# A change to a kernel

A Trainium2 kernel in raw Bass. Each change is traced through the code before it is run; then its result is given, and at the end why.

## The inputs

From the reference program:

~~~python
D_MODEL = 1024
BATCH = 1
SEQ = 256
DEPTH = 4
N_MIXERS = 3
N_LAYERS_A = (DEPTH + 2) // 3
N_LAYERS_B = (DEPTH + 1) // 3
N_LAYERS_C = DEPTH // 3
HEAD_DIM = 64
ROT_DIM = HEAD_DIM // 4
ROPE_THETA = 500000.0
NORM_EPS = 1e-6
NEG_INF = -1e30
Q_BLOCK = 128
DIFF_HEADS = D_MODEL // (2 * HEAD_DIM)
DIFF_QK_WIDTH = DIFF_HEADS * 2 * HEAD_DIM
DIFF_V_DIM = 2 * HEAD_DIM
DIFF_SUBLN_EPS = 1e-5
MOBA_HEADS = D_MODEL // HEAD_DIM
MOBA_BLOCK = 256
MOBA_TOPK = 3
NSA_HEADS = D_MODEL // HEAD_DIM
NSA_GROUPS = NSA_HEADS // 4
NSA_REP = NSA_HEADS // NSA_GROUPS
NSA_Q_BLOCK = 64
CMP_LEN = 32
CMP_STRIDE = 16
CMP_HIDDEN = 4 * HEAD_DIM
SLC_BLOCK = 64
SLC_TOPK = 16
WINDOW = 512
FORCED_SCORE = 1e9
NSA_KV_WIDTH = NSA_GROUPS * HEAD_DIM
NSA_IN_WIDTH = NSA_HEADS * HEAD_DIM + 6 * NSA_KV_WIDTH + 3 * NSA_HEADS
D_FF = 2816
DEPTH_2 = 2
RET_HEADS = D_MODEL // 128
RET_QK_DIM = 64
RET_V_DIM = 128
RET_QK = RET_HEADS * RET_QK_DIM
RET_V = RET_HEADS * RET_V_DIM
CHUNK = 128
N_MOD = 6
def setup_inputs(seed=0):
    out = dict(first_inputs(seed))
    for name, value in second_inputs(seed + 1).items():
        if name != "x":
            out[name + "_2"] = value
    return out
def setup_inputs(seed=0):
    import zlib
    import numpy as np
    out = dict(_drawn_inputs(seed))
    spreads = {}
    factors = {'b_ada_2': 8.0, 'norm1_2': 8.0, 'pool_scale_2': 8.0, 'norm2_2': 8.0, 'final_norm_2': 2.869}
    for name, (base, spread) in spreads.items():
        noise = np.random.default_rng([zlib.crc32(name.encode()), seed]).standard_normal(out[name].shape)
        drawn = base * np.exp(spread * noise) if base else spread * noise
        out[name] = jnp.asarray(drawn.astype(out[name].dtype))
    for name, factor in factors.items():
        out[name] = (out[name] * factor).astype(out[name].dtype)
    return out
~~~

## The kernel

This version passes the check below. Parts that the changes do not touch are left out, as marked.

~~~python
import math
from contextlib import ExitStack
import numpy as np
import concourse.bass as bass
from concourse import mybir
F32 = mybir.dt.float32
F32R = mybir.dt.float32r
BF16 = mybir.dt.bfloat16
ALU = mybir.AluOpType
ACT = mybir.ActivationFunctionType
AX = mybir.AxisListType
P = 128
D = 1024
S = 256
# ... lines 15 to 20 left out
HW = TW // 2
NSPLIT = 6
# ... lines 23 to 26 left out
SCALE = 0.125
# ... lines 28 to 78 left out
NSA_BLOCKS = ((1024, 512), (1536, 512), (2048, 512), (0, 512), (2560, 48), (512, 512))
# ... lines 80 to 89 left out
        self.buf, self.turn, self.src, self.rows, self.free, self.after = i % 4, i // 4 + 1, src, rows, free, after
def build(nc, a, out, mods, turned, turned_qk):
    ctx = ExitStack()
    with ctx:
# ... lines 94 to 108 left out
        def sem(name):
            return ctx.enter_context(nc.semaphore(name))
        HI = [sb(f"HI{i}", [P, HW], F32R) for i in range(NSPLIT)]
# ... lines 112 to 117 left out
        H = sb("H", [P, 2, D])
        G = [sb(f"G{i}", [P, D]) for i in range(4)]
        M = sb("M", [P, 2, D])
# ... lines 121 to 131 left out
        ps = ctx.enter_context(nc.psum_tensor("ps", [P, 8, 512], F32))
# ... lines 133 to 137 left out
        steps = []
# ... lines 139 to 145 left out
        NK = len(steps)
        for st in steps:
# ... lines 148 to 161 left out
        def tile_rows(w, st, between=None, first=0):
# ... lines 163 to 167 left out
        def tile_cols(w, c0, nw, half, st, kind="w", what=None):
# ... lines 169 to 186 left out
        for st in steps:
# ... lines 188 to 204 left out
        for i, t in enumerate(plan):
            t.i, t.buf = i, i % NRAW
            landings[t.buf] += 16 * min(len(t.loads), 2)
            t.landed = landings[t.buf]
# ... lines 209 to 220 left out
        for st in steps:
            mine = [t.n0 for t in plan if t.step is st and t.kind == "w"]
# ... lines 223 to 225 left out
        s_g = [sem(f"s_g{i}") for i in range(4)]
# ... lines 227 to 233 left out
        s_mixw = sem("s_mixw")
        s_b = sem("s_b")
        s_mods = sem("s_mods")
        s_out = sem("s_out")
        s_hi = sem("s_hi")
        s_lo = sem("s_lo")
        s_used = sem("s_used")
        s_ada = sem("s_ada")
        s_adm = sem("s_adm")
        s_adt = sem("s_adt")
        s_adr = sem("s_adr")
        s_sel = sem("s_sel")
# ... lines 246 to 251 stand in the diff
        s_h = sem("s_h")
        s_u = sem("s_u")
        s_pv = sem("s_pv")
        s_rv = sem("s_rv")
        s_pw = sem("s_pw")
        s_m = sem("s_m")
        s_rg = sem("s_rg")
        s_fl = sem("s_fl")
        s_xh = sem("s_xh")
        s_xl = sem("s_xl")
        s_cp = sem("s_cp")
        s_sg = sem("s_sg")
# ... lines 264 to 341 left out
        bounds = []
# ... lines 343 to 378 left out
        def gains_for(b):
# ... lines 380 to 384 left out
            else:
                l = steps[b.k].i
                w, r = (("norm1_2", 0) if steps[b.k].kind == "mix2" else ("norm2_2", 3))
                ready = 16 * sum(len(x.ada) for x in steps[:b.k - 1])
# ... lines 389 to 404 left out
        for st in steps:
# ... lines 406 to 412 left out
        for st in steps:
# ... lines 414 to 508 left out
        for st in steps:
# ... lines 510 to 516 left out
        def stats_of(k, t):
            c = (k % 2) * 16 + 8 * t
            return [ST[:, c + j:c + j + 1] for j in range(8)]
        def part(x, h):
            return x[:, h * 512:(h + 1) * 512]
# ... lines 522 to 531 left out
        def root_of(st, t):
            b = bounds[st.k]
            return stats_of(st.k, t)[7], b.at["pw"] + b.na + t + 1
        def end_token(st, t):
            return (s_end0, st.k + 1) if t == 0 else (s_used, st.w1)
        def by_halves(st):
            return not bounds[st.k + 1].fold
        def half_token(st, t):
            return s_half, 2 * sum(by_halves(x) for x in steps[:st.k]) + t + 1
        block = ctx.enter_context(nc.Block())
        @block.sync
        def _(e):
            def rows_of_x(t):
                e.dma_start(H[:, t, :], a["x"][0, t * P:(t + 1) * P, :]).then_inc(s_h0[t], 16)
            def windows_of(st, h):
                if h == 0:
                    e.wait_ge(s_used, steps[st.k - 1].w1)
# ... lines 549 to 556 left out
                                w[st.j, 1, r0:r0 + 512, :].rearrange("(c p) n -> p c n", p=P)).then_inc(s_cw, 16)
            rows_of_x(0)
            for t in plan:
                if t.i >= NRAW:
                    old = plan[t.i - NRAW]
                    if old.kind == "w":
                        e.wait_ge(s_lo, old.n0 + 2)
                    else:
                        e.wait_ge(s_ada, 4 * old.n0 + 4)
                for n, (dst, src) in enumerate(t.loads):
                    first = t.i == 0 and n < 2
                    e.dma_start(dst(RAW[t.buf]), src).then_inc(s_first if first else s_raw[t.buf], 16)
                    if t.i == 0 and n == 1:
# ... lines 570 to 579 stand in the diff
                e.wait_ge(s_lo, n + 1)
                return n % NSPLIT
            def turn(dst, srcs):
                for c, v in enumerate(srcs):
                    i = e.transpose(dst[:, c * P:(c + 1) * P], v, ident)
                return i
            def flip(t, h, b, signal, rows=M):
                turn(ps[:, b, :], [rows[:, t, (4 * h + c) * P:(4 * h + c + 1) * P] for c in range(4)]).then_inc(signal, 1)
            def first_rows(k):
                b = bounds[k]
                for h in range(2):
                    if k == 0:
                        e.wait_ge(s_h0[0], 16)
                    else:
                        e.wait_ge(s_h, b.at["h"] + 1 + h)
                    flip(0, h, h, s_fl, H)
            def scaled_rows(b, t, h):
                e.wait_ge(s_m, b.at["m"] + 2 * t + 1 + h)
                flip(t, h, 4 * t + h, s_fl)
            def last_hook(st, k, t, chunks):
                if (k, t) == (chunks - 2, 1) and bounds[st.k + 1].fold:
                    first_rows(st.k + 1)
            def tokens_by(n, k2, t, b, nw, xh, xl):
                s = n % NSPLIT
                if xh is not None:
                    e.wait_ge(s_xh, xh)
                for c in range(2):
                    k = 2 * k2 + c
                    for q in (HI, LO):
                        e.matmul(ps[:, b + t, 0:nw], XH[:, k, t * P:(t + 1) * P], q[s][:, c * nw:(c + 1) * nw],
                                 start=(k == 0 and q is HI), stop=False)
                if xl is not None:
                    e.wait_ge(s_xl, xl)
                for c in range(2):
                    k = 2 * k2 + c
                    i = e.matmul(ps[:, b + t, 0:nw], XL[:, k, t * P:(t + 1) * P], HI[s][:, c * nw:(c + 1) * nw],
                                 start=False, stop=(k == 7))
                return i
            def first_block(st, nw):
                b = bounds[st.k]
                fl = b.at["fl"]
                def second_rows():
                    for h in range(2):
                        if st.k == 0:
                            e.wait_ge(s_h0[1], 16)
                        else:
                            e.wait_ge(s_h, b.at["h"] + 3 + h)
# ... lines 627 to 633 left out
                for k2 in range(4):
                    tokens_by(st.w0 + k2, k2, 1, 2, nw, fl + 3 + k2 // 2, fl + 3 + k2 // 2).then_inc(s_used, 1)
            def modulated_block(st, nw):
# ... lines 637 to 662 left out
                for k2 in range(2):
                    e.wait_ge(s_hi, st.w0 + 4 + k2 + 1)
                    s = (st.w0 + 4 + k2) % NSPLIT
                    for X in (XH, XL):
                        for c in range(2):
                            k = 2 * k2 + c
                            e.matmul(ps[:, 0, 0:nw], X[:, k, 0:P], HI[s][:, c * nw:(c + 1) * nw],
                                     start=(k == 0 and X is XH), stop=False)
# ... lines 671 to 677 left out
                for k2 in range(4):
                    lows(1, k2)
                    rests(1, k2).then_inc(s_used, 1)
            def block_begun(st, nw):
                for k2 in range(4):
                    w = st.w0 + 4 + k2
                    s = taken(w)
                    if k2 < 2:
                        for c in range(2):
                            e.matmul(ps[:, 0, 0:nw], XH[:, 2 * k2 + c, 0:P], LO[s][:, c * nw:(c + 1) * nw],
                                     start=False, stop=False)
                    else:
                        tokens_by(w, k2, 0, 0, nw, None, None)
                    tokens_by(w, k2, 1, 0, nw, None, None).then_inc(s_used, 1)
            def later_block(st, n, nw, between=None, b=None):
                if b is None:
                    b = 2 * ((n + 1) % 2)
                if n >= 2:
                    e.wait_ge(s_cp, st.c["cp"] + n - 1)
                for k2 in range(4):
                    if between is not None:
                        between(k2)
                    w = st.w0 + 4 * n + k2
                    taken(w)
                    for t in range(2):
                        i = tokens_by(w, k2, t, b, nw, None, None)
                    i.then_inc(s_used, 1)
            def rows_by(w, th, tl, chunks, groups, ready, hook, end0, halves=False, beside_last=None):
                def product(k, t, nh):
                    s = (w + k) % NSPLIT
                    for x, qs in ((th, (HI, LO)), (tl, (HI,))):
                        for q in qs:
                            i = e.matmul(ps[:, 4 + 2 * t + nh, :], x(k, t), q[s][:, nh * 512:nh * 512 + 512],
                                         start=(k == 0 and q is HI and x is th), stop=(k == chunks - 1 and x is tl))
                    return i
                k0 = 0
                for size in groups:
                    for t in range(2):
                        for k in range(k0, k0 + size):
                            if t == 0:
                                taken(w + k)
                            s = (w + k) % NSPLIT
                            ready(k, t)
                            if halves and k == chunks - 2:
                                hook(k, t)
                                if t == 0:
                                    taken(w + k + 1)
                                ready(k + 1, t)
                                for c in (k, k + 1):
                                    i = product(c, t, 0)
                                i.then_inc(s_half, 1)
                                for c in (k, k + 1):
                                    if t == 1 and c == k + 1 and beside_last is not None:
                                        beside_last()
                                    i = product(c, t, 1)
                                    if t == 1:
                                        i.then_inc(s_used, 1)
                                    elif c == k + 1:
                                        i.then_inc(end0, 1)
                                hook(k + 1, t)
                                break
                            for x, qs in ((th, (HI, LO)), (tl, (HI,))):
                                for q in qs:
                                    for nh in range(2):
                                        i = e.matmul(ps[:, 4 + 2 * t + nh, :], x(k, t), q[s][:, nh * 512:nh * 512 + 512],
                                                     start=(k == 0 and q is HI and x is th),
                                                     stop=(k == chunks - 1 and x is tl))
                            if t == 1:
                                i.then_inc(s_used, 1)
                            elif k == chunks - 1:
                                i.then_inc(end0, 1)
                            hook(k, t)
                    k0 += size
            def no_hook(k, t):
                pass
            def early_rows(st):
                b = bounds[st.k + 1]
                return (lambda: scaled_rows(b, 0, 0)) if b.mod and b.add == "gated" else None
            def ffn(st):
# ... lines 757 to 763 left out
                for jp in range(1 if st.fold else 2, JP):
# ... lines 765 to 767 left out
                    for k2 in range(4):
                        n = st.w0 + 4 * jp + k2
                        taken(n)
                        for t in range(2):
                            i = tokens_by(n, k2, t, b, 512, None, None)
                        i.then_inc(s_used, 1)
                def ready(k, t):
                    if t == 0 and k % 2 == 0:
                        e.wait_ge(s_al, c["al"] + k // 2 + 1)
                def hook(k, t):
                    last_hook(st, k, t, FC)
                    if t == 1 and k == ADA_SUMS and st.ada:
                        if c["adm"] == 0:
                            e.wait_ge(s_sel, 1)
                        e.wait_ge(s_adr, c["adm"] + 1)
                        e.wait_ge(s_af, c["af"] + JP - 1)
                        e.matmul(ps[0:48, 0, 0:32], ROW[:, 64:112], SEL[:, :], start=True, stop=True).then_inc(s_adm, 1)
                rows_by(st.w0 + 4 * JP, lambda k, t: AH[:, k, t * P:(t + 1) * P],
                        lambda k, t: AL[:, k, t * P:(t + 1) * P], FC, [1] * 18 + [4], ready, hook, s_end0,
                        by_halves(st), early_rows(st))
            def turned_block(st, q, srcs):
                if q >= 1:
                    e.wait_ge(s_tn, st.c["tn"] + 2 * q)
                turn(ps[:, 4, :], srcs[:4])
                turn(ps[:, 5, :], srcs[4:]).then_inc(s_tb, 1)
            def scores(st, i, q, k, decay=False, b=None):
                b = 2 * (i % 2) if b is None else b
                for j in range(2):
                    if decay:
                        ops = ((0, 256, k(j, 0, 128), q(j, 0, 256)), (256, 128, k(j, 128, 128), q(j, 128, 128)))
                    else:
                        ops = ((0, 128, q(j, 0, 128), k(j, 0, 128)), (128, 256, q(j, 128, 128), k(j, 0, 256)))
                    masked = not decay
                    for m, (c0, nw, x, y) in enumerate(ops):
                        o = e.matmul(ps[:, b + j, c0:c0 + nw], x, y, start=not (masked and m), stop=not masked,
                                     skip_group_check=masked)
                if masked:
# ... lines 805 to 807 left out
                    for j in range(2):
                        for c0 in (0, 256):
                            o = e.matmul(ps[:, b + j, c0:c0 + P], IB[:, :], MB[:, :], start=False, stop=True,
                                         skip_group_check=True)
                o.then_inc(s_sc, 1)
            def clock(n=4):
                for _ in range(n):
                    e.matmul(ps[:, 7, 0:384], ident, cst("mask"), start=True, stop=True)
            def probs_turned(st, i, nj):
# ... lines 817 to 819 left out
                for j in range(nj):
                    o = turn(ps[:, 4 + j, :], [SB[:, i % 3, j, c * P:(c + 1) * P] for c in range(3)])
# ... lines 822 to 838 left out
            def rows_of_outputs(st, w, hook, end0):
                def ready(k, t):
# ... lines 841 to 852 left out
            def pair_scores(st, i):
                QT, KT = st.t["QT"], st.t["KT"]
                scores(st, i, lambda j, c0, n: QT[64 * j:64 * j + 64, i, c0:c0 + n],
                       lambda j, c0, n: KT[64 * j:64 * j + 64, i, c0:c0 + n], False, bank_of(i))
            def softmax_attention(st):
# ... lines 858 to 887 left out
                def hook(k, t):
# ... lines 889 to 905 left out
            def nsa(st):
                c, x = st.c, st.t
                TM, QT, KSW, DT, E, HS, HK, HV, KC, VB, PC, PTC = (x[v] for v in (
# ... lines 909 to 962 left out
                def gates():
                    e.wait_ge(s_tn, c["tn"] + 8)
                    for k2 in range(4):
# ... lines 966 to 974 left out
                        i.then_inc(s_used, 1)
# ... lines 976 to 1085 left out
                def ready(k, t):
# ... lines 1087 to 1092 left out
                def hook(k, t):
# ... lines 1094 to 1099 left out
            def mix2(st):
                c, x = st.c, st.t
                QT, KT, VV, PI, PL, WG = (x[v] for v in ("QT", "KT", "VV", "PI", "PL", "WG"))
# ... lines 1103 to 1108 left out
                def bands():
                    e.wait_ge(s_cp, c["cp"] + 7)
                    e.wait_ge(s_ma, c["ma"] + 4)
                    for g in range(4):
                        band = st.bands[g // 2]
                        if g % 2 == 0:
                            e.wait_ge(s_g[band.buf], 16 * band.turn)
# ... lines 1116 to 1221 left out
        def _(e):
# ... lines 1223 to 1225 left out
            def split(upto):
                for n in range(made[0], min(upto, NS)):
                    t, h = split_of[n]
                    if t.i == 0:
                        e.wait_ge(s_raw[t.buf] if h else s_first, 32)
                    elif h == 0:
                        e.wait_ge(s_raw[t.buf], t.landed)
                    if n >= NSPLIT:
                        e.wait_ge(s_used, n - NSPLIT + 1)
                    g = gains_at(n)
                    if g is None:
                        e.activation(HI[n % NSPLIT][:, 0:t.width], RAW[t.buf][:, h * t.width:(h + 1) * t.width],
                                     ACT.Copy).then_inc(s_hi, 1)
# ... lines 1239 to 1247 left out
            def square(src, total, scale, signal):
                u = squares[0] % 2
                squares[0] += 1
                if squared[u] is not None:
                    e.wait_ge(*squared[u])
                signalled[signal.name] += 1
                squared[u] = (signal, signalled[signal.name])
                e.activation(JUNK[:, u * 512:u * 512 + src.shape[1]], src, ACT.Square, scale=scale,
                             accum_out=total).then_inc(signal, 1)
            def high(t, h, b, turned, n, signal):
                e.wait_ge(turned, n)
                e.activation(XH[:, 4 * h:4 * h + 4, t * P:(t + 1) * P], ps[:, b, :].rearrange("p (c n) -> p c n", n=P),
                             ACT.Copy).then_inc(signal, 1)
            def phase(st):
                if st.k > 0:
                    e.wait_ge(s_used, steps[st.k - 1].w1)
                    if steps[st.k - 1].ada:
                        e.wait_ge(s_mods, st.c["mods"])
            def output_half_squares(b, t, h):
                e.wait_ge(*(end_token if h else half_token)(steps[b.k - 1], t))
                square(ps[:, 4 + 2 * t + h, :], stats_of(b.k, t)[h], D ** -0.5, s_sq)
            def output_squares(b, t):
                s0, s1 = stats_of(b.k, t)[:2]
                e.wait_ge(*end_token(steps[b.k - 1], t))
                square(ps[:, 4 + 2 * t, :], s0, D ** -0.5, s_sq)
                e.wait_ge(s_y, b.at["y"] + 2 * t + 1)
                square(ps[:, 5 + 2 * t, :], s1, D ** -0.5, s_sq)
            def row_squares(b, t):
                for h, total in enumerate(stats_of(b.k, t)[4:6]):
                    if b.k == 0:
                        e.wait_ge(s_h0[t], 16)
                    else:
                        e.wait_ge(s_h, b.at["h"] + 2 * t + h + 1)
                    square(part(H[:, t, :], h), total, D ** -0.5, s_sq)
            def folded(b):
                w = steps[b.k].w0
                if b.add is not None:
                    output_squares(b, 0)
                    split(w + 4)
                for h in range(2):
                    high(0, h, h, s_fl, b.at["fl"] + h + 1, s_xh)
                if b.add is not None:
                    output_squares(b, 1)
                    split(w + 5)
                else:
                    split(4)
                row_squares(b, 0)
# ... lines 1295 to 1305 stand in the diff
                    for h in range(2):
                        output_half_squares(b, 0, h)
                    split(w + 3)
                row_squares(b, 0)
                if b.add == "normed":
                    output_half_squares(b, 1, 0)
                split(w + 4)
                if b.add == "normed":
                    output_half_squares(b, 1, 1)
                for h in range(2):
                    high(0, h, h, s_fl, b.at["fl"] + h + 1, s_xh)
                row_squares(b, 1)
                split(w + 6)
            def second_rows(st):
                b = bounds[st.k]
# ... lines 1321 to 1323 left out
                if st.fold:
                    row_squares(b, 1)
            def ffn(st):
# ... lines 1327 to 1329 left out
                def activations_high(jp):
                    g = c["af"] + jp
                    e.wait_ge(*fetched(g))
                    e.activation(AH[:, 2 * jp:2 * jp + 2, :].rearrange("p j (t q i) -> p (j t) q i", t=2, q=4),
                                 AX[:, g % 3, :].rearrange("p (q m i) -> p m q i", q=4, m=4), ACT.Copy).then_inc(s_ah, 1)
                for jp in range(JP):
# ... lines 1336 to 1344 left out
                    e.wait_ge(s_used, st.w0 + 4 * jp + 4)
                    if jp >= 2:
                        e.wait_ge(s_af, c["af"] + jp - 1)
                    if st.fold:
                        for t in range(2):
                            r, n = root_of(st, t)
                            e.wait_ge(s_pw, n)
# ... lines 1352 to 1359 left out
            def copy_out(st, n, dst, b, nw, func=ACT.Copy):
                e.wait_ge(s_used, st.w0 + 4 * n + 4)
                if st.fold:
                    for t in range(2):
                        r, at = root_of(st, t)
                        e.wait_ge(s_pw, at)
                        i = e.activation(dst[:, t], ps[:, b + t, 0:nw], func, scale=r)
                    i.then_inc(s_cp, 1)
                else:
                    e.activation(dst, ps[:, b:b + 2, 0:nw], func).then_inc(s_cp, 1)
            def turned_out(st, q, X, scale=1.0, b=4):
                e.wait_ge(s_tb, st.c["tb"] + q + 1)
                for t in range(2):
                    e.activation(X[:, :, t * P:(t + 1) * P], ps[:, b + t, :].rearrange("p (c n) -> p c n", n=P), ACT.Copy,
                                 scale=scale).then_inc(s_tn, 1)
            def exchanged_out(st, q, X, scale=1.0):
                AX = st.t["AX"]
                e.wait_ge(*fetched_qk(st, q))
                e.activation(X.rearrange("p m (t q i) -> p (m t) q i", t=2, q=4),
                             AX[:, q % 2 if st.kind != "mix2" else 0, :].rearrange("p (q m i) -> p m q i", q=4, m=8),
                             ACT.Copy, scale=scale).then_inc(s_qt, 1)
            def mask_made(st):
                e.activation(st.t["IB"][:, :], ident, ACT.Copy)
                e.activation(st.t["MB"][:, :], cst("mask")[:, 0:P], ACT.Copy).then_inc(s_mk, 1)
# ... lines 1384 to 1395 left out
            def probs(st, i, nj):
# ... lines 1397 to 1399 left out
                e.activation(st.t["PT"][:, i % 2, 0:nj, :], ps[:, 4:4 + nj, 0:384], ACT.Copy).then_inc(s_pt, 1)
# ... lines 1401 to 1407 left out
            def diff_or_moba(st):
# ... lines 1409 to 1413 left out
                for n in range(6):
# ... lines 1415 to 1425 left out
                    if n >= 2:
                        X, scale = (QT, SCALE) if n < 4 else (KT, 1.0)
# ... lines 1428 to 1445 left out
            def nsa(st):
                c, x = st.c, st.t
                TM, QT, KSW, XC, GS, HS, HK, HV, KC, PC, PTC, PT = (x[v] for v in (
# ... lines 1449 to 1452 left out
                def block_out(n):
                    c0, nw = NSA_BLOCKS[n]
# ... lines 1455 to 1472 left out
                e.wait_ge(s_used, st.w0 + 20)
                e.activation(x["GT"], ps[0:48, 4, 0:S], ACT.Copy).then_inc(s_gq, 1)
                split(st.w0 + 24)
                e.wait_ge(s_gf, 1)
                for t in range(2):
                    r, n = root_of(st, t)
                    e.wait_ge(s_pw, n)
# ... lines 1480 to 1482 left out
                for kv in range(2):
                    e.wait_ge(s_ht, kv + 1)
                    hid = ps[:, 6 + kv, 256:376].rearrange("p (m g n) -> p m g n", m=2, g=4)
                    if kv == 0:
                        e.activation(HK[:, :, :, 0:15], hid, ACT.Copy).then_inc(s_hc, 1)
# ... lines 1488 to 1503 left out
                def scores_copied(half):
                    e.wait_ge(s_cq, half + 1)
                    e.activation(x["CT"][:, half * S:half * S + S], ps[:, 6 + half, 0:S], ACT.Copy).then_inc(s_cr, 1)
# ... lines 1507 to 1519 left out
                def first_head(u):
# ... lines 1521 to 1523 left out
                    e.activation(PT[:, u % 2, 0, :], ps[:, 2 if u == 15 else 4, 0:384], ACT.Copy).then_inc(s_pt, 1)
                def pair_high(p):
                    e.wait_ge(s_co, c["co"] + p + 1)
                    e.activation(XH[:, p, :], ps[:, 6 + p % 2, 0:S], ACT.Copy).then_inc(s_oh, 1)
# ... lines 1528 to 1549 left out
            def mix2(st):
                c, x = st.c, st.t
                TQ, QT, KT, VV, GW, PI, GA, PL, PSC = (x[v] for v in ("TQ", "QT", "KT", "VV", "GW", "PI", "GA", "PL", "PSC"))
# ... lines 1553 to 1558 left out
                for n in range(11):
# ... lines 1560 to 1574 left out
                    elif n == 10:
                        split(st.w0 + 47)
                        e.wait_ge(s_used, st.w0 + 42)
                        for g in range(4):
                            e.wait_ge(s_pg, c["pg"] + 2 * (g // 2) + 2)
                            e.activation(XH[:, g, :], ps[:, 4 + g // 2, (g % 2) * S:(g % 2) * S + S], ACT.Copy,
                                         scale=PSC[:, g:g + 1]).then_inc(s_ph, 1)
# ... lines 1582 to 1599 left out
                e.wait_ge(s_used, st.w0 + 48)
# ... lines 1601 to 1614 left out
        def _(e):
            at = [0, 0]
            def split(upto):
                while at[0] < len(plan):
                    t = plan[at[0]]
                    if t.kind == "w":
# ... lines 1621 to 1625 left out
                        if g is None:
                            e.tensor_tensor(LO[n % NSPLIT][:, 0:w], RAW[t.buf][:, at[1] * w:(at[1] + 1) * w],
                                            HI[n % NSPLIT][:, 0:w].bitcast(F32), ALU.subtract).then_inc(s_lo, 1)
# ... lines 1629 to 1644 left out
            def ada_tile(t):
                q, half = t.what
                A = t.step.t["ACC"][:, q, :]
                if q == 0 and half == 0 and t.step.k > 0:
                    e.wait_ge(s_used, steps[t.step.k - 1].w1)
                if t.n0 == 0:
                    e.wait_ge(s_cs, 1)
                e.wait_ge(s_raw[t.buf], t.landed)
                for c in range(4):
                    kc = 4 * half + c
                    src = RAW[t.buf][:, c * 512:(c + 1) * 512]
                    if kc == 0:
                        e.tensor_scalar(A, src, CS[:, kc:kc + 1], None, ALU.mult).then_inc(s_ada, 1)
# ... lines 1658 to 1665 left out
            def phase(st):
                if st.k > 0:
                    e.wait_ge(s_used, steps[st.k - 1].w1)
                    if steps[st.k - 1].ada:
                        e.wait_ge(s_mods, st.c["mods"])
            def by_gain(b, t):
                s0, s1, v = stats_of(b.k, t)[:3]
                e.wait_ge(s_g[b.g1.buf], 16 * b.g1.turn)
                if by_halves(steps[b.k - 1]):
                    for h in range(2):
                        e.wait_ge(s_sq, b.f_sq[t] + h + 1)
                        if h == 1:
                            e.tensor_scalar(v, s0, s1, 1e-6, ALU.add, ALU.add).then_inc(s_v, 1)
                        e.scalar_tensor_tensor(out=part(M[:, t, :], h), in0=ps[:, 4 + 2 * t + h, :], scalar=b.coef,
                                               in1=part(G[b.g1.buf], h), op0=ALU.mult, op1=ALU.mult).then_inc(s_y, 1)
                    return
                e.wait_ge(*end_token(steps[b.k - 1], t))
                for h in (1, 0):
                    if h == 0:
                        e.wait_ge(s_sq, b.f_sq[t] + 1)
                    e.scalar_tensor_tensor(out=part(M[:, t, :], h), in0=ps[:, 4 + 2 * t + h, :], scalar=b.coef,
                                           in1=part(G[b.g1.buf], h), op0=ALU.mult, op1=ALU.mult).then_inc(s_y, 1)
                e.wait_ge(s_sq, b.f_sq[t] + 2)
                e.tensor_scalar(v, s0, s1, 1e-6, ALU.add, ALU.add).then_inc(s_v, 1)
            def added(b, t):
                r = stats_of(b.k, t)[3]
                e.wait_ge(s_y, b.at["y"] + 2 * t + 2)
                e.wait_ge(s_pw, b.f_pw[t])
                for h in range(2):
                    e.scalar_tensor_tensor(out=part(H[:, t, :], h), in0=part(M[:, t, :], h), scalar=r,
                                           in1=part(H[:, t, :], h), op0=ALU.mult, op1=ALU.add).then_inc(s_h, 1)
            def gated(b, t, h):
                if h == 0:
                    e.wait_ge(s_g[b.g1.buf], 16 * b.g1.turn)
                e.wait_ge(*(half_token if h == 0 else end_token)(steps[b.k - 1], t))
                e.tensor_tensor(part(M[:, t, :], h), ps[:, 4 + 2 * t + h, :], part(G[b.g1.buf], h), ALU.mult
                                ).then_inc(s_y, 1)
                e.wait_ge(s_y, b.at["y"] + 2 * t + h + 1)
                e.tensor_tensor(part(H[:, t, :], h), part(H[:, t, :], h), part(M[:, t, :], h), ALU.add).then_inc(s_h, 1)
            def mean_square(b, t):
                n0, n1, v2 = stats_of(b.k, t)[4:7]
                e.wait_ge(s_sq, b.h_sq[t])
                e.tensor_scalar(v2, n0, n1, 1e-6, ALU.add, ALU.add).then_inc(s_pv, 1)
            def weighted(b, t, h):
                e.wait_ge(s_h, b.at["h"] + 2 * t + h + 1)
                e.tensor_tensor(part(M[:, t, :], h), part(H[:, t, :], h), part(G[b.g.buf], h), ALU.mult
# ... lines 1712 to 1733 stand in the diff
                m = part(M[:, t, :], h)
                e.scalar_tensor_tensor(out=m, in0=m, scalar=stats_of(b.k, t)[7], in1=part(G[b.sh.buf], h),
                                       op0=ALU.mult, op1=ALU.add).then_inc(s_m, 1)
            def modulated(b):
                n, w = b.at, steps[b.k].w0
                def first_low(h):
                    low(0, h, h, s_xh, n["fl"] + h + 1, s_xl)
                e.wait_ge(s_g[b.g.buf], 16 * b.g.turn)
                e.wait_ge(s_g[b.sc.buf], 16 * b.sc.turn)
                e.scalar_tensor_tensor(out=G[b.g.buf][:, :], in0=G[b.sc.buf][:, :], scalar=1.0, in1=G[b.g.buf][:, :],
                                       op0=ALU.add, op1=ALU.mult).then_inc(s_rg, 1)
                if b.add == "normed":
                    by_gain(b, 0)
                    added(b, 0)
                else:
                    for h in range(2):
                        gated(b, 0, h)
                e.wait_ge(s_rg, n["rg"] + 1)
                weighted(b, 0, 0)
                mean_square(b, 0)
                weighted(b, 0, 1)
                e.wait_ge(s_g[b.sh.buf], 16 * b.sh.turn)
                for h in range(2):
                    shifted(b, 0, h)
                if b.add == "normed":
# ... lines 1759 to 1761 left out
                    weighted(b, 1, 0)
                    mean_square(b, 1)
                else:
                    for h in range(2):
                        gated(b, 1, h)
                    first_low(0)
                    mean_square(b, 1)
                    weighted(b, 1, 0)
                first_low(1)
                if b.add == "normed":
                    weighted(b, 1, 1)
                    shifted(b, 1, 0)
                else:
                    shifted(b, 1, 0)
                    weighted(b, 1, 1)
# ... lines 1777 to 1797 left out
            def ffn(st):
# ... lines 1799 to 1806 left out
                for jp in range(JP):
# ... lines 1808 to 1821 left out
                    else:
                        e.tensor_tensor(AF[:, i], SG[:, i], ps[:, b:b + 2, S:2 * S], ALU.mult).then_inc(s_af, 1)
# ... lines 1824 to 1831 left out
                if st.ada:
# ... lines 1833 to 1839 left out
                    e.tensor_reduce(ROW[:, 64:112], AX[:, :, :].rearrange("p a (b i) -> p (a b) i", i=32), mybir.AxisListType.X,
                                    ALU.add).then_inc(s_adr, 1)
# ... lines 1842 to 1845 left out
                    e.tensor_tensor(r, ps[0:48, 0, 0:32], r, ALU.add).then_inc(s_row, 1)
                split(st.w1 + 2)
            def rotate(st, n, v, half, cos, sin):
                nh = v.shape[2]
# ... lines 1850 to 1863 left out
                e.tensor_tensor(x2, R[2], R[3], ALU.add).then_inc(s_rt, 1)
# ... lines 1865 to 1877 left out
            def reciprocals(st, i):
                e.wait_ge(s_ex, st.c["ex"] + i + 1)
                e.reciprocal(st.t["RC"][:, i], st.t["SM"][:, i]).then_inc(s_rc, 1)
# ... lines 1881 to 1893 left out
            def diff(st):
# ... lines 1895 to 1901 left out
                e.tensor_scalar(SGN[:, :], SGN[:, :], 1.0 - linit, None, ALU.mult).then_inc(s_sgn, 1)
                e.tensor_tensor(LM[:, 0:4:2, :], LM[:, 0:4:2, :], LM[:, 1:4:2, :], ALU.mult).then_inc(s_lam, 1)
                e.wait_ge(s_lam, c["lam"] + 1)
                e.tensor_reduce(LS[:, 0:2], LM[:, 0:4:2, :], AX.X, ALU.add).then_inc(s_lam, 1)
# ... lines 1906 to 1911 left out
                e.tensor_scalar(LS[:, 5:6], LS[:, 4:5], -linit, None, ALU.add).then_inc(s_lam, 1)
                e.wait_ge(s_sgn, c["sgn"] + 1)
                def difference(i):
# ... lines 1915 to 1918 left out
                    e.scalar_tensor_tensor(out=CF[:, i], in0=SM[:, i, :, 0], scalar=LS[:, 5:6], in1=RC[:, i, :, 1],
                                           op0=ALU.mult, op1=ALU.mult).then_inc(s_cf, 1)
                    e.wait_ge(s_cf, c["cf"] + i + 1)
                    X = SB[:, i % 3]
# ... lines 1923 to 1926 left out
                def in_place(i):
                    r = ST[:, 36 + 6 * i:38 + 6 * i]
                    e.wait_ge(s_er, c["er"] + i + 1)
                    e.tensor_tensor(r, r, RC[:, i, :, 0], ALU.mult).then_inc(s_ef, 1)
# ... lines 1931 to 1951 left out
            def moba(st):
# ... lines 1953 to 1956 left out
                def in_place(i):
                    e.wait_ge(s_rc, c["rc"] + i + 1)
                    e.wait_ge(s_mix, c["mix"] + i + 1)
                    e.tensor_tensor(M[:, :, i * P:(i + 1) * P].rearrange("p t (h d) -> p t h d", d=64),
                                    ps[:, 6 + i % 2, 0:256].rearrange("p (t h d) -> p t h d", t=2, d=64),
                                    RC[:, i].unsqueeze(3).to_broadcast([P, 2, 2, 64]), ALU.mult).then_inc(s_o, 1)
# ... lines 1963 to 1976 left out
            def nsa(st):
# ... lines 1978 to 1987 left out
                def weights(u):
# ... lines 1989 to 1993 left out
                    e.tensor_tensor(CG[:, u], RC[:, u], GS[:, :, h0:h0 + 2, 1 + u % 2], ALU.mult).then_inc(s_cg, 1)
                    e.wait_ge(s_cg, c["cg"] + u + 1)
                    v = SB[:, u % 3, 0, 0:P]
                    e.tensor_scalar(v, v, CG[:, u, 0, 0:1], None, ALU.mult).then_inc(s_d0, 1)
# ... lines 1998 to 2010 left out
                for kv in range(2):
                    e.wait_ge(s_tn, c["tn"] + 2 * kv + 2)
                    for odd in range(2):
                        hs = slice(64 * odd, 64 * odd + 64)
                        for w in range(2):
# ... lines 2016 to 2019 left out
                            e.tensor_tensor(E[hs, kv, 8 * w:8 * w + 8], src, pos, ALU.add).then_inc(s_e, 1)
# ... lines 2021 to 2026 left out
                e.tensor_scalar(GS[:, :, :, :], GS[:, :, :, :], 1.0, None, ALU.add).then_inc(s_gs, 1)
                e.wait_ge(s_gs, 2)
                e.reciprocal(GS[:, :, :, :], GS[:, :, :, :]).then_inc(s_gs, 1)
# ... lines 2030 to 2037 left out
                for g in range(4):
                    e.tensor_tensor(VB[:, g], ps[:, 7, g * 64:(g + 1) * 64].unsqueeze(1).to_broadcast([P, 4, 64]),
                                    cst("bmask").unsqueeze(2).to_broadcast([P, 4, 64]), ALU.mult).then_inc(s_vb, 1)
                def masked(h):
# ... lines 2042 to 2045 left out
                    e.tensor_tensor(pc, ps[:, 6 + h, 0:S].rearrange("p (t h n) -> p t h n", t=2, n=16)[:, :, :, 0:15], cm,
                                    ALU.add).then_inc(s_cm, 1)
# ... lines 2048 to 2053 left out
                def compressed_weights(h):
                    pc, sc, cc = PC[:, :, 8 * h:8 * h + 8, 0:15], SC[:, :, 8 * h:8 * h + 8], CC[:, :, 8 * h:8 * h + 8]
                    e.wait_ge(s_ce, h + 1)
                    e.tensor_reduce(sc, pc, AX.X, ALU.add).then_inc(s_cm, 1)
                    e.wait_ge(s_cm, 6 * h + 4)
                    e.reciprocal(cc, sc).then_inc(s_cm, 1)
                    e.wait_ge(s_cm, 6 * h + 5)
                    e.tensor_tensor(cc, cc, GS[:, :, 8 * h:8 * h + 8, 0], ALU.mult).then_inc(s_cg2, 1)
                    e.wait_ge(s_cg2, h + 1)
                    e.tensor_tensor(pc, pc, cc.unsqueeze(3).to_broadcast([P, 2, 8, 15]), ALU.mult).then_inc(s_cm, 1)
# ... lines 2064 to 2097 left out
            def mix2(st):
                c, x = st.c, st.t
                TQ, SB, DEC, PSC, GW, GA = (x[v] for v in ("TQ", "SB", "DEC", "PSC", "GW", "GA"))
# ... lines 2101 to 2110 left out
                def in_place(i):
# ... lines 2112 to 2115 left out
                    for q in range(4):
                        t, h = q // 2, 2 * i + q % 2
                        e.scalar_tensor_tensor(out=M[:, t, h * P:(h + 1) * P], in0=ps[:, 4 + i % 2, q * P:(q + 1) * P],
                                               scalar=r[:, q:q + 1], in1=GW[:, t, h * P:(h + 1) * P],
                                               op0=ALU.mult, op1=ALU.mult).then_inc(s_o, 1)
# ... lines 2121 to 2163 left out
                def gated(t):
                    if t == 0:
                        e.wait_ge(s_pd, c["pd"] + 2)
                        e.wait_ge(s_pe0, c["pe0"] + 2)
                    else:
                        e.wait_ge(s_used, st.w0 + 56)
                    for h in range(2):
                        m = part(M[:, t, :], h)
                        e.tensor_tensor(m, GA[:, t, h * 512:(h + 1) * 512], ps[:, 4 + 2 * t + h, :], ALU.mult
                                        ).then_inc(s_gt, 1)
                        e.wait_ge(s_gt, c["gt"] + 2 * t + h + 1)
                        e.tensor_tensor(m, m, GA[:, t, D + h * 512:D + (h + 1) * 512], ALU.add).then_inc(s_gm, 1)
# ... lines 2176 to 2192 left out
        def _(e):
# ... lines 2194 to 2216 left out
            def modulated(b):
                if b.add == "normed":
                    for t in range(2):
# ... lines 2220 to 2222 left out
                        v2, r2 = stats_of(b.k, t)[6:8]
# ... lines 2224 to 2226 left out
                for t in range(2):
                    v2, r2 = stats_of(b.k, t)[6:8]
                    e.wait_ge(s_pv, b.at["pv"] + t + 1)
                    root(r2, v2)
            def folded(b):
                if b.add is not None:
                    for t in range(2):
                        _, _, v, r, _, _, _, _ = stats_of(b.k, t)
                        e.wait_ge(s_v, b.at["v"] + t + 1)
                        root(r, v)
                for t in range(2):
                    _, _, _, _, n0, n1, v2, r2 = stats_of(b.k, t)
# ... lines 2239 to 2373 left out
~~~

## The check

Each version is built for the chip and then run in the instruction-level simulator with its race detector on. The run must end, and the outputs must be finite and agree with the reference within bounds. A version can fail by a data race, a semaphore race, a deadlock, NaN or inf, wrong values, a read of memory that it has not written, or a refusal by the build. The simulator fills memory that was never written with NaN and refuses most reads of bytes that still belong to an earlier tile.

## Change 1, to the kernel above

~~~diff
--- before.py
+++ after.py
@@ -246,6 +246,7 @@
         s_row = sem("s_row")
         s_end0 = sem("s_end0")
         s_half = sem("s_half")
+        s_scaled = sem("s_scaled")
         s_sq = sem("s_sq")
         s_y = sem("s_y")
         s_v = sem("s_v")
@@ -570,10 +571,11 @@
                         rows_of_x(1)
                 if t.kind == "w" and t.step.kind == "nsa" and t.n0 - t.step.w0 in (12, 22):
                     windows_of(t.step, (t.n0 - t.step.w0) // 20)
-            for t in range(2):
-                e.wait_ge(s_m, bounds[NK].at["m"] + 2 * t + 2)
-                e.dma_start(out[0, t * P:(t + 1) * P, :], M[:, t, :]).then_inc(s_out, 16)
-            e.wait_ge(s_out, 32)
+            e.wait_ge(s_m, bounds[NK].at["m"] + 2)
+            e.dma_start(out[0, 0:P, :], M[:, 0, :]).then_inc(s_out, 16)
+            e.wait_ge(s_m, bounds[NK].at["m"] + 3)
+            e.dma_start(out[0, P:S, 512:D], M[:, 1, 512:D]).then_inc(s_out, 16)
+            e.wait_ge(s_out, 48)
         @block.tensor
         def _(e):
             def taken(n):
@@ -1295,11 +1297,19 @@
             def output_rows(b):
                 e.wait_ge(s_const, 2)
                 e.activation(stats_of(b.k, 1)[7], ONE[:, :], ACT.Sqrt)
-                for t in range(2):
-                    row_squares(b, t)
-                    r2 = stats_of(b.k, t)[7]
-                    e.wait_ge(s_rv, t + 1)
-                    e.activation(r2, r2, ACT.Sqrt).then_inc(s_pw, 1)
+                row_squares(b, 0)
+                r2 = stats_of(b.k, 0)[7]
+                e.wait_ge(s_rv, 1)
+                e.activation(r2, r2, ACT.Sqrt).then_inc(s_pw, 1)
+                row_squares(b, 1)
+                r2 = stats_of(b.k, 1)[7]
+                e.wait_ge(s_rv, 2)
+                e.activation(r2, r2, ACT.Sqrt).then_inc(s_pw, 1)
+                e.wait_ge(s_u, b.at["u"] + 3)
+                e.wait_ge(s_pw, b.h_pw[1])
+                e.activation(M[:, 1, 0:512], M[:, 1, 0:512], ACT.Copy, scale=r2).then_inc(s_scaled, 1)
+                e.wait_ge(s_scaled, 1)
+                e.dma_start(out[0, P:S, 0:512], M[:, 1, 0:512]).then_inc(s_out, 16)
             def modulated(b):
                 w = steps[b.k].w0
                 if b.add == "normed":
@@ -1712,22 +1722,31 @@
                                 ).then_inc(s_u, 1)
             def output_rows(b):
                 n = b.at
-                for t in range(2):
-                    v2, r2 = stats_of(b.k, t)[6:8]
-                    for h in range(2):
-                        gated(b, t, h)
-                    if t == 0:
-                        e.wait_ge(s_g[b.g.buf], 16 * b.g.turn)
-                    weighted(b, t, 0)
-                    mean_square(b, t)
-                    weighted(b, t, 1)
-                    e.wait_ge(s_pv, n["pv"] + t + 1)
-                    e.reciprocal(r2, v2).then_inc(s_rv, 1)
-                    e.wait_ge(s_pw, b.h_pw[t])
-                    for h in range(2):
-                        e.wait_ge(s_u, n["u"] + 2 * t + h + 1)
-                        m = part(M[:, t, :], h)
-                        e.tensor_scalar(m, m, r2, None, ALU.mult).then_inc(s_m, 1)
+                v2, r2 = stats_of(b.k, 0)[6:8]
+                for h in range(2):
+                    gated(b, 0, h)
+                e.wait_ge(s_g[b.g.buf], 16 * b.g.turn)
+                weighted(b, 0, 0)
+                mean_square(b, 0)
+                weighted(b, 0, 1)
+                e.wait_ge(s_pv, n["pv"] + 1)
+                e.reciprocal(r2, v2).then_inc(s_rv, 1)
+                e.wait_ge(s_pw, b.h_pw[0])
+                for h in range(2):
+                    e.wait_ge(s_u, n["u"] + h + 1)
+                    m = part(M[:, 0, :], h)
+                    e.tensor_scalar(m, m, r2, None, ALU.mult).then_inc(s_m, 1)
+                v2, r2 = stats_of(b.k, 1)[6:8]
+                for h in range(2):
+                    gated(b, 1, h)
+                weighted(b, 1, 0)
+                mean_square(b, 1)
+                e.wait_ge(s_pv, n["pv"] + 2)
+                e.reciprocal(r2, v2).then_inc(s_rv, 1)
+                e.wait_ge(s_pw, b.h_pw[1])
+                e.wait_ge(s_h, n["h"] + 4)
+                e.scalar_tensor_tensor(out=M[:, 1, 512:D], in0=H[:, 1, 512:D], scalar=r2, in1=G[b.g.buf][:, 512:D],
+                                       op0=ALU.mult, op1=ALU.mult).then_inc(s_m, 1)
             def shifted(b, t, h):
                 e.wait_ge(s_pw, b.h_pw[t])
                 e.wait_ge(s_u, b.at["u"] + 2 * t + h + 1)
~~~

### Trace

1. The diff, hunk by hunk.
   - Semaphores: `s_scaled` is added.
   - Sync queue: the two row stores of `out` (each waiting `s_m`) become a store of rows 0..127 after `s_m >= m+2`, a store of rows 128..255, columns 512..1023, after `s_m >= m+3`, and a last wait `s_out >= 48`.
   - Scalar `output_rows`: the loop is unrolled. After the second Sqrt come waits on `s_u` and `s_pw`, an ACT Copy scaling `M[:,1,0:512]` in place, a wait on `s_scaled`, and a DMA of that half.
   - Vector `output_rows`: the loop is unrolled. For t=1, `weighted(b,1,1)` is gone, and one `scalar_tensor_tensor` forms H·r2·G into `M[:,1,512:D]`.

2. Counts on `s_m`. For t=0 the vector loop gives 2 increments, so m+2 means both halves of `M[:,0]` are scaled. For t=1 one increment gives m+3. Before the change there were 4. `output_rows` serves `bounds[NK]`, the last bound, so no later `at["m"]` should depend on the total. The sync waits of m+2 and m+3 match.

3. Counts on `s_u`. `weighted` ends in `.then_inc(s_u, 1)`. It runs as (0,0), (0,1), (1,0), giving u+1, u+2, u+3. The scalar wait is `b.at["u"] + 3`, met by (1,0), the half that scalar then reads. The vector waits for t=0 are u+1 and u+2. Nothing printed waits for u+4.

4. Counts on `s_out`. Three DMAs add 16 each, so the total is 48. The Trainium skill's DMA page warns that several DMAs in flight on one semaphore make an intermediate value meaningless. Here only the full 48 is awaited, so all three must have landed. Could two queues incrementing one semaphore be a semaphore race? The increments are from sync and scalar DMAs, and the single wait equals the sum of all increments, so no subset can meet it. The earlier code likewise had two in flight with one wait on the total. If other `s_out` users existed, the earlier wait of 32 would have counted them; it equalled exactly the two stores.

5. Scalar queue waits. `row_squares(b,1)` waits `s_h >= h+3` and h+4 and squares H in halves. The Sqrt on r2 waits `s_rv >= 2`. Vector issues the second reciprocal after `mean_square(b,1)`, which waits `s_sq >= h_sq[1]`, from scalar's squares. No circle: scalar's squares need `gated(b,1,h)`, which vector issues before `mean_square`. Scalar's first Sqrt waits `s_rv >= 1`, from vector t=0, which waits on row_squares(b,0). Then vector waits `h_pw[0]`, met by the first Sqrt. Then `s_pw >= h_pw[1]` on vector is met by the second Sqrt. Scalar next waits `s_u >= u+3`, already issued by vector before `mean_square(b,1)`. It closes with no deadlock.

6. Do the rv waits use absolute values? `s_rv` 1 and 2 were `t + 1` before, same values.

7. r2 read on scalar. The Sqrt writes `stats_of(b.k,1)[7]`; then Copy uses it as `scale=r2`. The VectorE page warns a ScalarE result used as the next op's scale is read stale without a semaphore. The `s_pw >= b.h_pw[1]` wait stands between, and `h_pw[1]` was what vector used to wait for the second Sqrt. It covers it. The warm-up `e.activation(stats_of(b.k, 1)[7], ONE, Sqrt)` writes the same byte first without an increment; the vector reciprocal writing it waits on `s_sq`, later than it on the scalar in-order queue. That was so before and is unchanged.

8. Activation with ACT.Copy and an AP scale. The kernel's `copy_out` does `e.activation(dst[:, t], ps..., func, scale=r)` with func=ACT.Copy, and mix2 uses `scale=PSC[:, g:g + 1]` on Copy. Both take a [P,1] AP, so the form is legal. In-place SBUF to SBUF of [P,512] fp32 on scalar streams element by element with identical patterns, as the Sqrt on r2 does. Copy is filler in every table set by the ScalarE page.

9. `M[:,1,0:512]` accesses. Writers: `gated(b,1,0)` writes M half 0, then the H add reads it, then `weighted(b,1,0)` writes it. Is the write after read ordered? `weighted` waits `s_h >= h+3`, from the H add (1,0), so the reader is done. Scalar's Copy waits u+3. Nothing on vector touches this half afterward. The DMA waits `s_scaled >= 1`, attached to the Copy. Ordered.

10. `M[:,1,512:D]`. `gated(b,1,1)` writes it and the H add (1,1) reads it and increments `s_h` to h+4. The new op writes it after `s_h >= h+4`: both write-after-read and the read of H are closed. Does `part` match? h=1 is 512:1024, D=1024.

11. Reads of the new op. H half 1 is written by vector and also read by scalar square; only reads. G[b.g.buf] was loaded: the wait `s_g >= 16*turn` sits at t=0 on this same queue, and `part(G,1)` was read by `weighted(b,0,1)`. Is the gain slot refilled? This is the last bound; a refill would have no user. If the load plan gates on a `s_u` count, no later load exists. r2 as a scalar pointer: [P,1] SBUF, with `s_pw >= h_pw[1]` waited for. Start partitions are all 0, so no quadrant trouble.

12. Values. Before: M = (H·G)·r2 in half 1; now (H·r2)·G, the same up to rounding. Half 0: scalar computes (H·G)·r2. Row 1's squares come from H, not M. `r2` on scalar is rebound to t=1 before the Copy, and t=1's column is right.

13. Store slices. `out[0,0:P,:]`, `out[0,P:S,512:D]` and `out[0,P:S,0:512]` cover the output exactly once. Scalar may issue DMAs as HWDGE, fp32 to fp32, no cast. Is `D` shadowed in the closures? Printed vector code uses `D ** -0.5` and `D + h * 512`, so it is 1024. Other scalar DMA use is not visible, but the skill's DMA page allows ACT as an issuing queue.

14. Semaphore budget: one more of the 256 on the core, of which some are reserved; the total is partly left out. The `s_scaled` wait of 1 has a single increment.

15. Is `mean_square(b,1)`'s old successor `weighted(b,1,1)` needed for spacing on `s_pv`? The reciprocal waits `pv+2`, covering v2. After it, `s_pw` orders r2.

16. Forecast: every new access has a closing wait. The riskiest is scalar's in-place Copy of `M[:,1,0:512]` with `r2`, closed by `s_u >= u+3` and `s_pw >= h_pw[1]`. What remains is the unseen semaphore total and the shared `s_out`, which the wait on the full 48 covers. A pass is expected.

Verdict before the run: it passes the check (chance of passing: 88 in 100).

### Result

The version passed the check. It also gave the right result on a Trainium2 chip.

## Why change 1 passed

A near version failed with a data race:

~~~text
PsumBankConflict: PSUM bank conflict (core 0): DVE READ(ps) and the earlier PE WRITE(ps) both use PSUM bank 7, partitions 0-31, and nothing orders them: the earlier instruction is PE instruction #12260 and engine DVE is only synchronized with PE instructions through #12254.
Prior Instruction I-15712 :  PE Matmult out=[dt.float32@ps_set+3840:[[4096, 128], [1, 256]]] in=[dt.float32r@HI3_52_set+768:[[1024, 128], [1, 256]], dt.float32r@AL15_251_set+5504:[[5632, 128], [1, 128]]] start_tensor_calc=False stop_tensor_calc=True tile_size=(128, 128) tile_position=(0, 0)  update:S[s_used]++1
[cut]
~~~

From that version to this one (the hunks that bear on the fault; 2 others are left out):

~~~diff
--- before.py
+++ after.py
@@ -706,12 +705,11 @@
                         i = tokens_by(w, k2, t, b, nw, None, None)
                     i.then_inc(s_used, 1)
-            def rows_by(w, th, tl, chunks, groups, ready, hook, end0, halves=False, beside_last=None, final=False):
-                def product(k, t, nh, c0=0, nw=512):
+            def rows_by(w, th, tl, chunks, groups, ready, hook, end0, halves=False, beside_last=None):
+                def product(k, t, nh):
                     s = (w + k) % NSPLIT
                     for x, qs in ((th, (HI, LO)), (tl, (HI,))):
                         for q in qs:
-                            i = e.matmul(ps[:, 4 + 2 * t + nh, c0:c0 + nw], x(k, t), q[s][:, nh * 512 + c0:nh * 512 + c0 + nw],
-                                         start=(k == 0 and q is HI and x is th), stop=(k == chunks - 1 and x is tl),
-                                         skip_group_check=nw < 512)
+                            i = e.matmul(ps[:, 4 + 2 * t + nh, :], x(k, t), q[s][:, nh * 512:nh * 512 + 512],
+                                         start=(k == 0 and q is HI and x is th), stop=(k == chunks - 1 and x is tl))
                     return i
                 k0 = 0
@@ -731,11 +729,4 @@
                                     i = product(c, t, 0)
                                 i.then_inc(s_half, 1)
-                                if final and t == 1:
-                                    for c in (k, k + 1):
-                                        i = product(c, t, 1, 0, 256)
-                                    i.then_inc(s_quarter, 1)
-                                    for c in (k, k + 1):
-                                        product(c, t, 1, 256, 256).then_inc(s_used, 1)
-                                    break
                                 for c in (k, k + 1):
                                     if t == 1 and c == k + 1 and beside_last is not None:
@@ -796,5 +787,5 @@
                 rows_by(st.w0 + 4 * JP, lambda k, t: AH[:, k, t * P:(t + 1) * P],
                         lambda k, t: AL[:, k, t * P:(t + 1) * P], FC, [1] * 18 + [4], ready, hook, s_end0,
-                        by_halves(st), early_rows(st), st.k + 1 == NK)
+                        by_halves(st), early_rows(st))
             def turned_block(st, q, srcs):
                 if q >= 1:
@@ -1748,23 +1737,13 @@
                     m = part(M[:, 0, :], h)
                     e.tensor_scalar(m, m, r2, None, ALU.mult).then_inc(s_m, 1)
-                s2, _, _, _, s0, s1, v2, r2 = stats_of(b.k, 1)
-                for q, (c0, nw, ready) in enumerate(((0, 512, half_token(steps[b.k - 1], 1)), (512, 256, (s_quarter, 1)),
-                                                     (768, 256, end_token(steps[b.k - 1], 1)))):
-                    m, x = M[:, 1, c0:c0 + nw], H[:, 1, c0:c0 + nw]
-                    e.wait_ge(*ready)
-                    e.tensor_tensor(m, ps[:, 6 + c0 // 512, c0 % 512:c0 % 512 + nw], G[b.g1.buf][:, c0:c0 + nw], ALU.mult
-                                    ).then_inc(s_y, 1)
-                    e.wait_ge(s_y, n["y"] + 2 + q + 1)
-                    e.tensor_tensor(x, x, m, ALU.add).then_inc(s_h, 1)
+                v2, r2 = stats_of(b.k, 1)[6:8]
+                for h in range(2):
+                    gated(b, 1, h)
                 weighted(b, 1, 0)
-                e.wait_ge(s_sq, b.h_sq[1])
-                e.tensor_scalar(v2, s0, s1, 1e-6, ALU.add, ALU.add).then_inc(s_pv, 1)
+                mean_square(b, 1)
                 e.wait_ge(s_pv, n["pv"] + 2)
-                e.wait_ge(s_sq, b.h_sq[1] + 1)
-                e.tensor_scalar(v2, v2, s2, None, ALU.add).then_inc(s_pv, 1)
-                e.wait_ge(s_pv, n["pv"] + 3)
                 e.reciprocal(r2, v2).then_inc(s_rv, 1)
                 e.wait_ge(s_pw, b.h_pw[1])
-                e.wait_ge(s_h, n["h"] + 5)
+                e.wait_ge(s_h, n["h"] + 4)
                 e.scalar_tensor_tensor(out=M[:, 1, 512:D], in0=H[:, 1, 512:D], scalar=r2, in1=G[b.g.buf][:, 512:D],
                                        op0=ALU.mult, op1=ALU.mult).then_inc(s_m, 1)
~~~

The easiest place to break is vector reading the last product from PSUM while TensorE is still writing it. In the new t=1 block, `gated(b, 1, h)` reads bank 6 + h. For h=0 it waits `half_token`, whose `s_half` follows the last bank 6 product; the matmuls still running write bank 7. For h=1, `e.wait_ge(*(half_token if h == 0 else end_token)(steps[b.k - 1], t))` waits `s_used` up to `st.w1`, after the last bank 7 matmul.

The near version let vector read columns 0 to 255 of bank 7 after `(s_quarter, 1)`, while `product(c, t, 1, 256, 256)` still wrote columns 256 to 511. The message shows this: `ps_set+3840` is 7·512 + 256. Each of the two chunks has 3 matmuls, so six follow the signal, and #12260 is six past #12254. The pairing of #12254 with `s_quarter` is likely, not named.

The rule is in the message and in the Trainium skill's PSUM page: guard by bank and quadrant, not by column.

The new accesses also hold. Scalar's Copy follows `s_u` at u+3 and `s_pw` at `h_pw[1]`, its store follows `s_scaled`, vector's fused write follows `s_h` at h+4, and the final wait takes all 48.

The trace in hindsight. The forecast was right. Steps 7, 9 and 10 decided the new SBUF accesses. No step examined the PSUM reads inside `gated(b, 1, h)`, the place the near version broke.

Step 3, "Nothing printed waits for u+4": `shifted` waits `b.at["u"] + 2 * t + h + 1`, which is u+4 at t=1, h=1; `output_rows` never calls it.

Step 13, "Printed vector code uses `D ** -0.5`": that stands in scalar's code; vector's printed use is `D + h * 512`.

Step 14's total and step 11's gain refill rested on left-out lines; the pass settles both for this build, along with the doubt over `s_out` shared by two queues.

To carry over. When a kernel's final rows are split into finer pieces across engines, check each PSUM read against the last matmul into that whole bank and quadrant, then check each new in-place SBUF write against the earlier readers of the same half.
